# A change to a kernel

A Trainium2 kernel in raw Bass. Each change is traced through the code before it is run; then its result is given, and at the end why.

## The inputs

From the reference program:

~~~python
D_MODEL = 1024
BATCH = 1
SEQ = 512
DEPTH = 1
DEC_BATCH = 8
DEC_SEQ = 16
PAST_LEN = 128
CHUNK = 64
ROPE_THETA = 10000.0
NORM_EPS = 1e-6
NEG_INF = -1e30
Q_BLOCK = 128
MLA_HEADS = 8
MLA_NOPE = 64
MLA_ROPE = 32
MLA_V = 64
MLA_QK = MLA_NOPE + MLA_ROPE
Q_LORA = 384
KV_LORA = 256
MLA_SCALE = MLA_QK ** -0.5
SWA_HEADS = 8
SWA_KV_HEADS = 2
SWA_GROUP = SWA_HEADS // SWA_KV_HEADS
SWA_HEAD_DIM = 64
WINDOW = 128
WINDOW_CHUNKS = WINDOW // CHUNK
BAND = (WINDOW_CHUNKS + 1) * CHUNK
SWA_BUF = WINDOW
SWA_SCALE = SWA_HEAD_DIM ** -0.5
N_BRANCH = 2
BRANCH_WIDTH = MLA_HEADS * MLA_V
D_FF = -(-8 * D_MODEL // (3 * 256)) * 256
IN_SPLITS = (Q_LORA, KV_LORA, MLA_ROPE,
             SWA_HEADS * SWA_HEAD_DIM, SWA_KV_HEADS * SWA_HEAD_DIM, SWA_KV_HEADS * SWA_HEAD_DIM,
             N_BRANCH * D_MODEL)
IN_WIDTH = sum(IN_SPLITS)
kernel_name = "chunk_causal_mla_swa_gated_hybrid_step"
_drawn_inputs = setup_inputs
def setup_inputs(seed: int = 0) -> dict:
    key = jax.random.key(seed)
    ks = jax.random.split(key, 24)
    f32 = jnp.float32
    def nrm(k, shape, scale=1.0):
        return jax.random.normal(k, shape, f32) * scale
    def gain(k, dim):
        return 1.0 + 0.1 * jax.random.normal(k, (DEPTH, dim), f32)
    return {
        "x_prompt": nrm(ks[0], (BATCH, SEQ, D_MODEL)),
        "x_sample": nrm(ks[1], (DEC_BATCH, DEC_SEQ, D_MODEL)),
        "cache_mla_ckv": nrm(ks[2], (DEPTH, DEC_BATCH, PAST_LEN, KV_LORA)),
        "cache_mla_kpe": nrm(ks[3], (DEPTH, DEC_BATCH, PAST_LEN, MLA_ROPE)),
        "cache_swa_k": nrm(ks[4], (DEPTH, DEC_BATCH, SWA_BUF, SWA_KV_HEADS, SWA_HEAD_DIM)),
        "cache_swa_v": nrm(ks[5], (DEPTH, DEC_BATCH, SWA_BUF, SWA_KV_HEADS, SWA_HEAD_DIM)),
        "g_pre_mix": gain(ks[6], D_MODEL),
        "w_in": nrm(ks[7], (DEPTH, D_MODEL, IN_WIDTH), D_MODEL ** -0.5),
        "g_q": gain(ks[8], Q_LORA),
        "w_uq": nrm(ks[9], (DEPTH, Q_LORA, MLA_HEADS * MLA_QK), Q_LORA ** -0.5),
        "g_kv": gain(ks[10], KV_LORA),
        "w_ukv": nrm(ks[11], (DEPTH, KV_LORA, MLA_HEADS, MLA_NOPE + MLA_V), KV_LORA ** -0.5),
        "swa_sinks": nrm(ks[12], (DEPTH, SWA_HEADS)),
        "w_branch": nrm(ks[13], (DEPTH, N_BRANCH, BRANCH_WIDTH, D_MODEL), BRANCH_WIDTH ** -0.5),
        "w_out": nrm(ks[14], (DEPTH, D_MODEL, D_MODEL), D_MODEL ** -0.5),
        "g_post_mix": gain(ks[15], D_MODEL),
        "g_pre_ffn": gain(ks[16], D_MODEL),
        "w_gate_up": nrm(ks[17], (DEPTH, D_MODEL, 2 * D_FF), D_MODEL ** -0.5),
        "w_down": nrm(ks[18], (DEPTH, D_FF, D_MODEL), D_FF ** -0.5),
        "g_post_ffn": gain(ks[19], D_MODEL),
    }
def setup_inputs(seed=0):
    import zlib
    import numpy as np
    out = dict(_drawn_inputs(seed))
    spreads = {}
    factors = {'swa_sinks': 8.0}
    for name, (base, spread) in spreads.items():
        noise = np.random.default_rng([zlib.crc32(name.encode()), seed]).standard_normal(out[name].shape)
        drawn = base * np.exp(spread * noise) if base else spread * noise
        out[name] = __import__('jax').numpy.asarray(drawn.astype(out[name].dtype))
    for name, factor in factors.items():
        out[name] = (out[name] * factor).astype(out[name].dtype)
    return out
~~~

## The kernel

This version passes the check below. Parts that the changes do not touch are left out, as marked.

~~~python
from contextlib import ExitStack
import numpy as np
import concourse.bass as bass
from concourse import mybir
F32 = mybir.dt.float32
F32R = mybir.dt.float32r
BF16 = mybir.dt.bfloat16
ALU = mybir.AluOpType
ACT = mybir.ActivationFunctionType
AX_X = mybir.AxisListType.X
P = 128
D = 1024
SEQ = 512
STREAMS = 8
FRAMES = 16
PAST = 128
CHUNK = 64
TOK = SEQ + STREAMS * FRAMES
TILES = TOK // P
HALF = TOK // 2
KD = D // P
HEADS = 8
NOPE, ROPE, VDIM = 64, 32, 64
QK = NOPE + ROPE
QL, KVL = 384, 256
HD = 64
KV_HEADS = 2
MIX_COLS = 1440
IN_CHUNK = 480
DFF = 2816
KF = DFF // P
EPS = 1e-6
MLA_SCALE = QK ** -0.5
SWA_SCALE = HD ** -0.5
KEYS = PAST + FRAMES
C_KV, C_PE, C_QS, C_KS, C_VS = QL, QL + KVL, QL + KVL + ROPE, 1184, 1312
IN0, G0, G1, BR0, WO0, GU0, DN0 = 0, 12, 20, 28, 36, 44, 88
SLOTS = DN0 + KF
TURNS = [(kind, t) for t in range(TILES) for kind in ("qlat", "ckv", "qs")]
# ... lines 40 to 61 stand in the diff
    if kind == "ckv":
        return "dve"
    if kind == "qs":
        return "act"
    return "act" if n % 2 else "dve"
def job_counts():
    act = dve = 0
    out = []
    for kind, n in JOBS:
        who = job_engine(kind, n)
        act += who != "dve"
        dve += who != "act"
        out.append((act, dve))
    return out
JOB_COUNTS = job_counts()
NCH = SEQ // CHUNK
UNITS = []
for n in range(4):
    UNITS += [("mla_s", n, 0), ("mla_p", 3, n)]
for n in range(4):
    UNITS += [("mla_p", 2, n), ("swa_s", n, 0)]
for n in range(4):
    UNITS += [("mla_p", 1, n), ("mla_p", 0, n)]
NU = len(UNITS)
def group_key(unit):
    return unit[0], 0 if unit[0] == "swa_s" else unit[1]
KEYS_IN_ORDER = [group_key(u) for u in UNITS]
FIRST_OF = [KEYS_IN_ORDER.index(KEYS_IN_ORDER[n]) == n for n in range(NU)]
LAST_OF = [KEYS_IN_ORDER[n] not in KEYS_IN_ORDER[n + 1:] for n in range(NU)]
ENDED = [KEYS_IN_ORDER[n] for n in range(NU) if LAST_OF[n]]
GROUP = [ENDED.index(key) for key in KEYS_IN_ORDER]
NGROUPS = len(ENDED)
GROUP_KIND = {g: key[0] for g, key in enumerate(ENDED)}
# ... lines 95 to 175 left out
def rope_tables():
    half = HD // 2
    inv = np.float32(10000.0) ** (-np.arange(half, dtype=np.float32) / np.float32(half))
    pos = np.concatenate([np.arange(SEQ), PAST + np.arange(STREAMS * FRAMES) % FRAMES]).astype(np.float32)
# ... lines 180 to 183 left out
def build_layer(nc, x_prompt, x_sample, cache_mla_ckv, cache_mla_kpe, cache_swa_k, cache_swa_v,
# ... lines 185 to 249 left out
    h_part = {(half, part): area(f"h_part{half}{part}", [P, 4, HALF], 10240 + 1280 * (2 * half + part))
              for half in range(2) for part in range(2)}
# ... lines 252 to 269 left out
    qs_Ts = area("qs_Ts", [P, STREAMS, 4, FRAMES], 29728)
# ... lines 271 to 279 left out
    ckv_Ta = area("ckv_Ta", [P, 2, STREAMS, KEYS], 37536)
    kpe_Ta = area("kpe_Ta", [P, STREAMS, KEYS], 39840)
    k_Ta = area("k_Ta", [P, STREAMS, KEYS], 40992)
    c_kpe = area("c_kpe", [P, STREAMS, ROPE], 42144)
    c_v = area("c_v", [P, STREAMS, P], 42400)
    c_ckv = area("c_ckv", [P, STREAMS, KVL], 15360)
    ckv_new = area("ckv_new", [P, STREAMS, KVL], 17408)
    c_k = area("c_k", [P, STREAMS, P], 19456)
    q_T = area("q_T", [P, HEADS, SEQ], 0)
    q_Ts = area("q_Ts", [P, STREAMS, HEADS, FRAMES], 4096)
    k_T = area("k_T", [P, HEADS, SEQ], 5120)
    v_new = area("v_new", [P, STREAMS, P], 9216)
    v_p = area("v_p", [P, 4, SEQ], 20480)
    qabs = area("qabs", [P, 2, STREAMS, HEADS, FRAMES], 22528)
# ... lines 294 to 296 left out
    qs_Tz = area("qs_Tz", [P, STREAMS, 2, 4, FRAMES], 33440)
# ... lines 298 to 300 left out
    os_lo = area("os_lo", [P, 4, TOK], 12800, F32R)
# ... lines 302 to 354 left out
    with ExitStack() as ctx:
        ps = ctx.enter_context(nc.psum_tensor("ps", [P, 8, 512], F32))
# ... lines 357 to 386 left out
        ct_full, ct_rdy, cv_done, co_hi, co_lo = (sem(n) for n in ("ct_full", "ct_rdy", "cv_done", "co_hi", "co_lo"))
# ... lines 388 to 418 left out
        def job_emptied(eng, j):
            who = job_engine(*JOBS[j])
            act, dve = JOB_COUNTS[j]
            if who == "act":
                eng.wait_ge(job_act, act)
            else:
                eng.wait_ge(job_dve, dve)
        def job_scale(kind):
            return {"qs": SWA_SCALE, "q": MLA_SCALE}.get(kind, 1.0)
        def job_index(kind, n):
            return JOBS.index((kind, n))
        def rope_out(eng, base, x1v, x2v, cosv, sinv, ta, tb, tc, td, outs):
# ... lines 431 to 435 left out
            for part, x1o, x2o in outs:
                eng.tensor_tensor(x1o, part(ta), part(tb), ALU.subtract).then_inc(pool_step, 1)
                eng.tensor_tensor(x2o, part(tc), part(td), ALU.add).then_inc(pool_step, 1)
# ... lines 439 to 442 left out
        def job_copies(kind, n, bank):
# ... lines 444 to 447 left out
            if kind == "qs":
                if n == 4:
                    return [(qs_Ts[:], bank.rearrange("p (i b t) -> p b i t", i=4, b=STREAMS))]
                return [(qs_T[:, 2 * n:2 * n + 2], bank.rearrange("p (i c n) -> p c i n", i=4, c=2))]
            if kind == "uq":
                t, half = divmod(n, 2)
                return [(q_t[:, t, 4 * half:4 * half + 4, :], bank[:, 0:384].rearrange("p (h n) -> p h n", h=4))]
            if kind == "q":
                t, half = divmod(n, 2)
                h4 = slice(4 * half, 4 * half + 4)
                if t == 4:
                    return [(q_Ts[0:QK, :, h4, :], bank[0:QK, :].rearrange("p (h b t) -> p b h t", h=4, b=STREAMS))]
                return [(q_T[0:QK, h4, t * P:(t + 1) * P], bank[0:QK, :].rearrange("p (h n) -> p h n", h=4))]
            if kind == "cache":
                return [(ckv_Ta[:, :, n, 0:PAST], bank[:, 0:256].rearrange("p (k n) -> p k n", k=2)),
                        (k_Ta[:, n, 0:PAST], bank[:, 256:384]), (kpe_Ta[64:96, n, 0:PAST], bank[0:32, 384:512])]
            if kind == "wuk":
                return [(wuk_T[:, 2 * n:2 * n + 2, :], bank[0:64, :].rearrange("p (h n) -> p h n", h=2))]
            if kind == "qabs":
                ct, half = divmod(n, 2)
                return [(qabs[:, ct, :, 4 * half:4 * half + 4, :],
                         bank.rearrange("p (h b t) -> p b h t", h=4, b=STREAMS))]
            if kind == "kt":
# ... lines 471 to 477 left out
        def o_copies(k, hi):
            kind, a, _ = UNITS[k]
            bank = ps[:, out_bank(GROUP[k]), :]
            o_s = os_hi if hi else os_lo
# ... lines 482 to 491 left out
        def _(sp):
# ... lines 493 to 544 left out
            job_emptied(sp, job_index("uq", 8))
            job_emptied(sp, job_index("uq", 9))
# ... lines 547 to 615 left out
        def _(pool):
# ... lines 617 to 637 left out
            for b in range(STREAMS):
# ... lines 639 to 645 left out
            job_emptied(pool, job_index("uq", 8))
            job_emptied(pool, job_index("uq", 9))
# ... lines 648 to 679 left out
            pool.wait_ge(job_full, job_index("wuk", 3) + 1)
# ... lines 681 to 687 left out
        def _(act):
            def split_hi(r, arrived, to=None):
                act.wait_ge(w_raw[r], arrived)
                act.activation(whi[:, r % 2, :] if to is None else to, raw[:, r, :], ACT.Copy).then_inc(w_hi, 1)
# ... lines 692 to 709 left out
            for t in range(TILES):
                for half in range(2):
                    n = 2 * t + half
                    act.wait_ge(h_tr, n + 1)
                    act.activation(h_hi[:, 4 * half:4 * half + 4, t * P:(t + 1) * P],
                                   ps[:, 5 + n % 3, :].rearrange("p (k n) -> p k n", k=4), ACT.Copy).then_inc(h_hi_rdy, 1)
# ... lines 716 to 730 left out
            def part_sum_hi(i):
                act.wait_ge(hs_sum, i + 1)
                act.activation(hs_hi[:, i], hs_raw[:, i], ACT.Copy).then_inc(hs_hi_rdy, 1)
# ... lines 734 to 742 left out
            def gate_split_hi(m):
# ... lines 744 to 751 left out
                act.activation(gp_hi[kind][:], gate_source(kind, p), ACT.Copy).then_inc(gp_hi_rdy, 1)
            def gate_read(n):
# ... lines 754 to 757 left out
                if kind == "m1":
                    if p:
                        act.wait_ge(g_c11, p)
                    act.activation(g_u1[:], ps[:, bank, 0:HALF], ACT.Copy).then_inc(g_u1_rdy, 1)
                elif kind == "m6":
                    if p >= 2:
                        act.wait_ge(g_c12, p - 1)
                    act.activation(g_u2[p % 2][:], ps[:, bank, 0:HALF], ACT.Copy).then_inc(g_u2_rdy, 1)
                elif kind == "m7":
                    if p:
                        act.wait_ge(g_c22, p)
                    act.activation(g_u3[:], ps[:, bank, 0:HALF], ACT.Copy).then_inc(g_u3_rdy, 1)
                elif kind == "m4":
                    if p >= 2:
                        act.wait_ge(g_st[p % 2][0], 16 * (p // 2))
                    act.activation(g_out_s[p % 2][0][:, HALF:TOK], ps[:, bank, 0:HALF], ACT.Copy).then_inc(g_c21, 1)
# ... lines 774 to 809 left out
            def pt_copy(u):
# ... lines 811 to 820 left out
                act.activation(to, src, ACT.Copy).then_inc(pt_act, 1)
            def o_evac(u):
                act.wait_ge(pv_done, u + 1)
                for dst, src in o_copies(u, True):
                    ins = act.activation(dst, src, ACT.Copy)
                ins.then_inc(o_hi, 1)
            def job(j):
                kind, n = JOBS[j]
                bank = ps[:, job_bank(j), :]
                who = job_engine(kind, n)
                if who == "dve":
                    return
                act.wait_ge(job_full, j + 1)
                if kind == "qlat":
                    act.activation(ql_hi[:, :, n * P:(n + 1) * P], bank[:, 0:384].rearrange("p (k n) -> p k n", k=3),
                                   ACT.Copy).then_inc(job_act, 1)
                else:
                    copies = job_copies(kind, n, bank)
                    for dst, src in copies:
                        ins = act.activation(dst, src, ACT.Copy, scale=job_scale(kind))
                    ins.then_inc(job_act, 1)
            for j in range(JOBS1 + len(AHEAD)):
                job(j)
            def chunk_exps(c):
                n, _, e0, d0 = swa_keys(c)
                at0 = d0 if c % 2 == 0 else 1 + d0
                act.wait_ge(c_nm, c + 1)
                for b in range(4):
                    s = 4 * (c % 2) + b
                    p0 = SWA_PLACE * (b % 2) + e0
                    act.activation(probs_s[:, s, at0:at0 + n + 1], ps[:, 4 + b // 2, p0:p0 + n + 1], ACT.Exp,
                                   bias=nm_c[:, s:s + 1], accum_out=sum_c[:, s:s + 1]).then_inc(c_exp, 1)
            def chunk_pt(c):
                act.wait_ge(ct_full, c + 1)
                if c:
                    act.wait_ge(cv_done, c)
                i0 = swa_tiles(c)[0][0]
                for g in range(2):
                    act.activation(pt_s[:, 2 * g:2 * g + 2, i0:2, :],
                                   ps[:, 2 + g, :].rearrange("p (b i n) -> p b i n", b=2, i=2)[:, :, i0:2, :],
                                   ACT.Copy).then_inc(ct_rdy, 1)
# ... lines 862 to 868 stand in the diff
                    job(j)
                if c:
                    chunk_out(c - 1)
# ... lines 872 to 883 stand in the diff
                    act.activation(om_hi[:, :, SEQ:TOK], ps[:, VALUE_BANK, :].rearrange("p (h n) -> p h n", h=4),
                                   ACT.Copy).then_inc(lv_hi, 1)
                if i >= 4 and LAST_OF[i - 4]:
                    o_evac(i - 4)
                if i < NU:
                    exps(i)
                if 2 <= i < NU + 2:
                    pt_copy(i - 2)
            with act.Fori(0, 2) as it:
                for j in range(4):
                    act.wait_ge(g_ld[j % 2], it * 32 + 16 * (j // 2 + 1))
                    act.activation(gate_r[:, j % 2], gate_r[:, j % 2], ACT.Sigmoid).then_inc(g_sig, 1)
                    after_slot(BR0, it, j)
                    act.wait_ge(b_sum, it * 4 + (j + 1))
                    act.activation(m_hi[:, bass.ds(it * 4 + j, 1), :].rearrange("p a n -> p (a n)"),
                                   mix_s[:, j % 2, :], ACT.Copy).then_inc(b_hi, 1)
            after_slot(WO0, 0, 0)
            after_slot(WO0, 0, 1)
            act.wait_ge(b_lo, 8)
            for j in range(4):
                split_hi(j, 16 * ((WO0 + 4 + j) // 4 + 1), wo_hi[:, j, :])
            def op_split_hi(m):
                kind, p = PRODUCTS[m]
                if kind in DIFFERENCES:
                    act.wait_ge(op_diff, difference_count(kind, p))
                else:
                    s = pair_slots(p)[kind == "m3"]
                    act.wait_ge(w_raw[s % 4], 16 * (s // 4 + 1))
                if p > 1:
                    act.wait_ge(op_used, product_count(kind, p - 1))
                act.activation(op_parts(kind, p)[0][:], op_source(kind, p), ACT.Copy).then_inc(op_hi_rdy, 1)
            def wo_square(half, t):
                if t < TILES - 1:
# ... lines 917 to 930 left out
            def h2_hi_copies(t):
                act.wait_ge(x1_st[t], 16)
                for half in range(2):
# ... lines 934 to 936 left out
                    act.activation(h2_hi[:, ks, t * P:(t + 1) * P], ps[:, 5 + n % 3, :].rearrange("p (k n) -> p k n", k=4),
                                   ACT.Copy).then_inc(h2_hi_rdy, 1)
                    act.activation(hT[:, 2 * t:2 * t + 2, ks, :], ps[:, 5 + n % 3, :].rearrange("p (k b n) -> p b k n", k=4, b=2),
                                   ACT.Copy).then_inc(h2_raw, 1)
# ... lines 941 to 955 left out
            def read_product(n):
# ... lines 957 to 960 left out
                if kind == "m1":
                    if p > 1:
                        act.wait_ge(c11_rdy, p - 1)
                    act.activation((u1 if p > 1 else u1_1)[:], ps[:, bank, 0:HALF], ACT.Copy).then_inc(u1_rdy, 1)
                elif kind == "m6":
                    if p > 1:
                        act.wait_ge(u_prod, 2 * p - 3)
                    act.activation(u2[p % 2][:], ps[:, bank, 0:HALF], ACT.Copy).then_inc(u2_rdy, 1)
                elif kind == "m7":
                    act.wait_ge(u_prod, 2 * p - 2)
                    act.activation(u3[:], ps[:, bank, 0:HALF], ACT.Copy).then_inc(u3_rdy, 1)
# ... lines 972 to 977 left out
            def sum_hi(i):
                act.wait_ge(sc_sum, i + 1)
                act.activation(sc_hi[:, i], sc_raw[:, i], ACT.Copy).then_inc(sc_hi_rdy, 1)
# ... lines 981 to 994 left out
            def gu_split_hi(u):
                act.wait_ge(u_prod, min(4 * u + 3, 2 * PAIRS - 1))
                act.activation(gu_hi[:, 2 * u:2 * u + 2, :], gu_f[:, 2 * u:2 * u + 2, :], ACT.Copy).then_inc(v_hi, 1)
# ... lines 998 to 1040 left out
        def _(pe):
# ... lines 1042 to 1106 left out
            for chunk in (1, 2):
                def z_bank_free(t):
                    if 5 * chunk + t >= 8:
                        pe.wait_ge(bank_empty, 5 * chunk + t - 7)
                for j in range(4):
                    tall(4 * chunk + j + 1, j % 2, IN_CHUNK, h_hi, h_lo, 2 * j, KD - 1, z_bank_free, z_mm, 5 * chunk)
# ... lines 1113 to 1120 left out
                if kind == "m1":
                    pe.wait_ge(g_c21, p - 1) if p >= 2 else pe.wait_ge(bank_empty, 10 + 5 * p)
                elif kind == "m2" and p >= 2:
                    pe.wait_ge(g_c11, p - 1)
                elif kind == "m5" and p >= 2:
                    pe.wait_ge(g_c12, p - 1)
                elif kind == "m6":
                    pe.wait_ge(g_u1_rdy, p + 1)
                elif kind == "m7":
                    pe.wait_ge(g_u2_rdy, p + 1)
                elif kind == "m4":
                    pe.wait_ge(g_u3_rdy, p + 1)
                elif kind == "m3":
                    pe.wait_ge(g_c22, p + 1)
                if p == 0 and i is not None:
                    pe.wait_ge(hs_lo_rdy, i + 1)
                for k in range(4):
                    w = slice(k * P, (k + 1) * P)
                    if left is None:
                        right = (hs_hi[:, i, k, :], hs_lo[:, i, k, :])
                    else:
                        cols = slice(left[1], left[1] + HALF)
                        right = (h_hi[:, left[0] + k, cols], h_lo[:, left[0] + k, cols])
                    ins = mm3(ps[:, bank, 0:HALF], (gp_hi[kind][:, w], gp_lo[kind][:, w]), right, first and k == 0, k == 3,
                              first)
                ins.then_inc(gp_used, 1)
            for n in range(NG):
                gate_product(n)
            def job(j):
                kind, n = JOBS[j]
                bank = ps[:, job_bank(j), :]
                if j in (2, 3):
                    pe.wait_ge(g_c21, GATE_PAIRS - 3 + j)
# ... lines 1154 to 1161 stand in the diff
                        ins = pe.transpose(bank[:, i * P:(i + 1) * P], z[:, n, i * P:(i + 1) * P], ident[:])
                elif kind == "ckv":
                    for i, c0 in enumerate((C_KV, C_KV + P, C_KS)):
                        pe.transpose(bank[:, i * P:(i + 1) * P], z[:, n, c0:c0 + P], ident[:])
                    ins = pe.transpose(bank[0:32, 384:512], z[:, n, C_PE:C_QS], ident[:])
                elif kind == "qs":
                    for i in range(4):
                        c0 = C_QS + i * P
                        ins = pe.transpose(bank[:, i * P:(i + 1) * P], z[:, n, c0:c0 + P], ident[:])
                elif kind == "uq":
                    t, half = divmod(n, 2)
                    job_emptied(pe, job_index("qlat", t))
                    if n == 0:
                        pe.wait_ge(wuq_rdy, 1)
                        pe.wait_ge(v_s_rdy, 1)
                        pe.wait_ge(z_st, 16 * 24)
                    rows = slice(t * P, (t + 1) * P)
                    cols = slice(384 * half, 384 * half + 384)
                    for k in range(3):
                        ins = mm3(bank[:, 0:384], (ql_hi[:, k, rows], ql_lo[:, k, rows]),
                                  (wuq_hi[:, k, cols], wuq_lo[:, k, cols]), k == 0, k == 2)
                elif kind == "q":
                    t, half = divmod(n, 2)
                    if n == 0:
                        pe.wait_ge(pool_step, Q_ROTATED)
                    for i in range(4):
                        ins = pe.transpose(bank[0:QK, i * P:(i + 1) * P], q_t[:, t, 4 * half + i, :], ident[:])
                elif kind == "cache":
                    pe.wait_ge(cache_in, 16 * 4)
                    pe.wait_ge(pool_step, Q_ROTATED)
                    for i in range(2):
                        pe.transpose(bank[:, i * P:(i + 1) * P], c_ckv[:, n, i * P:(i + 1) * P], ident[:])
                    pe.transpose(bank[:, 256:384], c_k[:, n, :], ident[:])
                    ins = pe.transpose(bank[0:32, 384:512], c_kpe[:, n, :], ident[:])
                elif kind == "wuk":
# ... lines 1197 to 1201 left out
                elif kind == "qabs":
                    ct, half = divmod(n, 2)
                    if n == 0:
                        for i in range(4):
                            job_emptied(pe, job_index("wuk", i))
                        job_emptied(pe, job_index("q", 8))
                        job_emptied(pe, job_index("q", 9))
# ... lines 1209 to 1212 left out
                elif kind == "kt":
# ... lines 1214 to 1223 left out
            def scores(u):
# ... lines 1225 to 1231 left out
                for c in range(2):
# ... lines 1233 to 1239 left out
                    elif kind == "mla_s":
                        for ct in range(2):
                            pe.matmul(out[:, 0:KEYS], qabs[:, ct, n, :, :], ckv_Ta[:, ct, n, :], start=(ct == 0), stop=False)
# ... lines 1243 to 1286 left out
                                                start=(i == 0), stop=(i == 1))
                else:
                    for i in range(a + 1):
                        for c in range(2):
                            h = 2 * b + c
                            ins = pe.matmul(bank[64 * c:64 * c + 64, b * P:(b + 1) * P], v_p[:, i, 64 * h:64 * h + 64],
                                            pt[:, c, i * P:(i + 1) * P], start=(i == 0), stop=(i == a))
                ins.then_inc(pv_done, 1)
            pe.wait_ge(z_rot, Z_ROTATED)
            pe.wait_ge(z_norm, 2 * TILES)
            for j in range(JOBS1 + len(AHEAD)):
                job(j)
            pe.wait_ge(v_s_rdy, 1)
            pe.wait_ge(probs_rdy, 6)
            def chunk_scores(c):
                n, k0, _, _ = swa_keys(c)
                if c:
                    pe.wait_ge(c_exp, 4 * c)
                for jp in range(2):
                    for g in range(2):
                        rows = slice(64 * g, 64 * g + 64)
                        p0 = SWA_PLACE * jp + k0
                        ins = pe.matmul(ps[:, 4 + g, p0:p0 + n], qs_T[rows, c, 2 * jp:2 * jp + 2, :],
                                        ks_T[rows, (c + 1) * CHUNK - n:(c + 1) * CHUNK], start=True, stop=True)
                ins.then_inc(c_full, 1)
            def chunk_turn(c):
                pe.wait_ge(c_norm, c + 1)
                if c:
                    pe.wait_ge(ct_rdy, 2 * c)
                for b in range(4):
                    for i, _ in swa_tiles(c):
                        ins = pe.transpose(ps[:, 2 + b // 2, 256 * (b % 2) + P * i:256 * (b % 2) + P * (i + 1)],
                                           probs_s[:, 4 * (c % 2) + b, 1 + P * i:1 + P * (i + 1)], ident[:])
# ... lines 1320 to 1332 stand in the diff
            for c in range(NCH):
                chunk_scores(c)
                for j in chunk_jobs(c, 0):
                    job(j)
                if c:
                    chunk_values(c - 1)
# ... lines 1339 to 1347 stand in the diff
                job_emptied(pe, j)
            pe.wait_ge(kpe_rdy, 1)
            pe.wait_ge(mask_in, 32)
            pe.wait_ge(tails_rdy, 4)
            pe.wait_ge(q_pad, 4)
            pe.wait_ge(new_in, 32)
            def latent_values():
                pe.wait_ge(o_hi, 4)
                pe.wait_ge(s_exp, 2 * NU)
                for h in range(0, HEADS, 2):
                    for ct in range(2):
                        for c in range(2):
                            ins = pe.matmul(ps[64 * c:64 * c + 64, VALUE_BANK, (h // 2) * P:(h // 2 + 1) * P],
                                            w_uv[:, ct, h + c, :], olat[:, ct, h + c, :], start=(ct == 0), stop=(ct == 1))
                ins.then_inc(lv_done, 1)
            def first_branch(k0, k1):
                wide(0, os_hi, os_lo, (2, 3), k0, k1, 4, 4)
            for i in range(NU):
                if i == 1:
                    job_emptied(pe, len(JOBS) - 2)
                    job_emptied(pe, len(JOBS) - 1)
                scores(i)
                if i >= 2:
                    turn(i - 2)
                if i >= 3:
                    outputs(i - 3)
            pe.wait_ge(w_lo, BRC + 1)
            pe.wait_ge(o_lo, lo_groups(ENDED.index(("swa_s", 0)) + 1))
            pe.wait_ge(s_exp, 2 * NU - 2)
            first_branch(0, 1)
            turn(NU - 2)
            outputs(NU - 3)
            latent_values()
# ... lines 1381 to 1385 left out
            for m in range(8):
                b = 4 * (m % 2)
                if m:
                    pe.wait_ge(w_lo, BRC + m + 1)
                    wide(m % 2, os_hi, os_lo, (b + 2, b + 3), 0, 4, 4, 4)
# ... lines 1391 to 1507 left out
        def _(dve):
# ... lines 1509 to 1540 left out
            def z_out(chunk):
                for t in range(TILES):
                    if t < TILES - 1:
                        dve.wait_ge(z_mm, 4 * chunk + t + 1)
                    else:
                        dve.wait_ge(w_used, 4 * (chunk + 1))
                    dve.tensor_copy(z[:, t, chunk * IN_CHUNK:(chunk + 1) * IN_CHUNK],
                                    ps[:, (5 * chunk + t) % 8, 0:IN_CHUNK]).then_inc(bank_empty, 1)
            z_out(0)
            def h_add(half, part):
                own = slice(4 * part, 4 * part + 4), slice(HALF * half, HALF * half + HALF)
                dve.tensor_tensor(h_part[half, part][:], h_hi[:, own[0], own[1]].bitcast(F32),
                                  h_lo[:, own[0], own[1]].bitcast(F32), ALU.add).then_inc(hs_part, 1)
# ... lines 1554 to 1599 left out
            def gate_read(n):
                kind, p = GATE_PRODUCTS[n]
                _, b_q, b_r = GATE_BANKS[p % 2]
                own = g_out_s[p % 2]
                if kind == "m2":
# ... lines 1605 to 1608 left out
                    dve.tensor_tensor(own[0][:, 0:HALF], ps[:, b_q, 0:HALF], g_u1[:], ALU.add).then_inc(g_c11, 1)
                elif kind == "m7":
# ... lines 1611 to 1614 left out
                    dve.tensor_tensor(own[1][:, HALF:TOK], ps[:, b_r, 0:HALF], g_u3[:], ALU.add).then_inc(g_c22, 1)
                elif kind == "m3":
                    dve.wait_ge(gp_used, n + 1)
                    dve.wait_ge(g_u2_rdy, p + 1)
                    dve.tensor_tensor(own[1][:, 0:HALF], ps[:, b_r, 0:HALF], g_u2[p % 2][:], ALU.add).then_inc(g_c12, 1)
            def rope_products(t):
                qk = z[:, t, C_QS:C_VS].rearrange("p (h d) -> p h d", d=HD)
                cos_b = cos_t[:, t, :].unsqueeze(1).to_broadcast([P, 10, 32])
                sin_b = sin_t[:, t, :].unsqueeze(1).to_broadcast([P, 10, 32])
                if t:
                    dve.wait_ge(z_rot, ROPE_STEPS * t)
                for to, x, factor in ((rope_a, qk[:, :, 0:32], cos_b), (rope_b, qk[:, :, 32:64], sin_b),
                                      (rope_c, qk[:, :, 32:64], cos_b), (rope_d, qk[:, :, 0:32], sin_b)):
                    dve.tensor_tensor(to[:], x, factor, ALU.mult).then_inc(z_rot, 1)
            def rope_sums(t):
                pairs = z[:, t, C_QS:C_KS].rearrange("p (i g d) -> p i g d", i=4, g=2)
                keys = z[:, t, C_KS:C_VS].rearrange("p (h d) -> p h d", d=HD)
                dve.wait_ge(z_rot, ROPE_STEPS * t + 4)
                for heads, to in ((slice(0, 4), pairs[:, :, 0, :]), (slice(4, 8), pairs[:, :, 1, :]), (slice(8, 10), keys)):
                    dve.tensor_tensor(to[:, :, 0:32], rope_a[:, heads], rope_b[:, heads], ALU.subtract).then_inc(z_rot, 1)
                    dve.tensor_tensor(to[:, :, 32:64], rope_c[:, heads], rope_d[:, heads], ALU.add).then_inc(z_rot, 1)
# ... lines 1636 to 1638 left out
            def key_rope_products():
                cos_k, sin_k = cos_t[:, :, 0:32:2], sin_t[:, :, 0:32:2]
                dve.wait_ge(z_rot, ROPE_STEPS * TILES)
                for to, x, factor in ((pe_part[0], pe_v[:, :, 0:16], cos_k), (pe_part[1], pe_v[:, :, 16:32], sin_k),
                                      (pe_part[2], pe_v[:, :, 16:32], cos_k), (pe_part[3], pe_v[:, :, 0:16], sin_k)):
                    dve.tensor_tensor(to, x, factor, ALU.mult).then_inc(z_rot, 1)
            def key_rope_sums():
                dve.wait_ge(z_rot, ROPE_STEPS * TILES + 4)
                dve.tensor_tensor(pe_v[:, :, 0:16], pe_part[0], pe_part[1], ALU.subtract).then_inc(z_rot, 1)
                dve.tensor_tensor(pe_v[:, :, 16:32], pe_part[2], pe_part[3], ALU.add).then_inc(z_rot, 1)
            def z_normalise(k):
                i, t = divmod(k, TILES)
                lo, width, g_b = ((0, QL, gq_b), (QL, KVL, gkv_b))[i]
                if t == 0:
                    dve.wait_ge(z_sd, i + 1)
                    dve.reciprocal(r_z[:, i, 0:TILES], sd_z[:, i, 0:TILES]).then_inc(z_rs, 1)
                    dve.wait_ge(z_rs, i + 1)
                dve.scalar_tensor_tensor(out=z[:, t, lo:lo + width], in0=z[:, t, lo:lo + width],
                                         scalar=r_z[:, i, t:t + 1], in1=g_b[:],
                                         op0=ALU.mult, op1=ALU.mult).then_inc(z_norm, 1)
            gate_difference("m5", 0)
            for m in range(3):
                gate_split_lo(m)
            z_out(2)
            dve.wait_ge(bank_empty, 15)
            dve.wait_ge(tab_in, 16 * 4)
            gate_difference("m6", 0)
            gate_split_lo(3)
            gate_difference("m7", 0)
            gate_split_lo(4)
            for n in range(NG):
                gate_read(n)
                if n + LEAD + 1 < NG and GATE_PRODUCTS[n + LEAD + 1][0] in DIFFERENCES:
# ... lines 1672 to 1687 stand in the diff
                dve.wait_ge(s_full, u + 1)
                dve.tensor_reduce(nm_c[:, col:col + 2], ps[:, b0:b0 + 2, 0:nk], AX_X, ALU.max, negate=True).then_inc(s_nm, 1)
            def normalise(u):
                nk = unit_keys(u)
                of_prompt, slot = probs_place(u)
                cols = slice(2 * (u % 4), 2 * (u % 4) + 2)
                to = (probs if of_prompt else probs_m)[:, 2 * slot:2 * slot + 2, 0:nk]
                dve.wait_ge(s_exp, 2 * u + 2)
                dve.reciprocal(inv_c[:, cols], sum_c[:, cols]).then_inc(s_inv, 1)
                dve.wait_ge(s_inv, u + 1)
                dve.tensor_tensor(to, to, inv_c[:, cols].unsqueeze(2).to_broadcast([P, 2, nk]), ALU.mult).then_inc(s_norm, 1)
            def pt_copy(u):
                w = unit_width(u)
                if turned_by(u) == "act":
                    return
                dve.wait_ge(pt_full, u + 1)
                if u >= 2:
                    dve.wait_ge(pv_done, u - 1)
                if turned_by(u) == "both":
                    to, src = (probs_T[:, u % 2, w:2 * w], ps[:, 5, 0:w])
                else:
                    to, src = (probs_T[:, u % 2, 0:2 * w], ps[:, turn_banks(u)[0], 0:2 * w])
                dve.tensor_copy(to, src).then_inc(pt_dve, 1)
            def o_evac(u):
                g = GROUP[u]
                if GROUP_KIND[g] == "mla_s":
                    return
                dve.wait_ge(o_hi, g + 1)
                for (dst, src), (hi_part, _) in zip(o_copies(u, False), o_copies(u, True)):
                    ins = dve.tensor_tensor(dst, src, hi_part.bitcast(F32), ALU.subtract)
                ins.then_inc(o_lo, 1)
            def job(j):
                kind, n = JOBS[j]
                bank = ps[:, job_bank(j), :]
                who = job_engine(kind, n)
                if who == "act":
                    return
                if kind == "qlat":
                    dve.wait_ge(job_act, JOB_COUNTS[j][0])
                    c = slice(n * P, (n + 1) * P)
                    dve.tensor_tensor(ql_lo[:, :, c], bank[:, 0:384].rearrange("p (k n) -> p k n", k=3),
                                      ql_hi[:, :, c].bitcast(F32), ALU.subtract).then_inc(job_dve, 1)
                    return
                dve.wait_ge(job_full, j + 1)
                for dst, src in job_copies(kind, n, bank):
                    if kind == "q":
                        ins = dve.tensor_scalar(dst, src, job_scale(kind), None, ALU.mult)
                    else:
                        ins = dve.tensor_copy(dst, src)
                ins.then_inc(job_dve, 1)
            for m in range(2):
                dve.wait_ge(g_st[0][m], 16 * (GATE_PAIRS // 2))
            for j in range(JOBS1):
                job(j)
            dve.wait_ge(job_full, JOBS1)
            dve.wait_ge(v_s_rdy, 1)
            dve.wait_ge(z_st, 16 * 24)
            dve.memset(probs_s[:, 0:4, 193:257], 0.0).then_inc(probs_rdy, 1)
            dve.memset(probs_s[:, 4:8, 1:65], 0.0).then_inc(probs_rdy, 1)
            dve.wait_ge(sink_in, 16)
            dve.wait_ge(job_act, JOB_COUNTS[JOBS1 - 1][0])
            dve.wait_ge(job_dve, JOB_COUNTS[JOBS1 - 1][1])
            for u in range(2):
                rows = slice(CHUNK * u, CHUNK * (u + 1))
                for at0 in SWA_SINK:
                    dve.tensor_copy(ps[rows, 4:6, at0:at0 + SWA_PLACE + 1:SWA_PLACE],
                                    sink_b[rows, u:HEADS:2].rearrange("p (g c) -> p g c", g=KV_HEADS)).then_inc(probs_rdy, 1)
            for j in range(JOBS1, JOBS1 + len(AHEAD)):
                job(j)
            for m in range(2):
                dve.wait_ge(g_st[1][m], 16 * (GATE_PAIRS // 2))
            def chunk_max(c):
                n, _, e0, _ = swa_keys(c)
                s = 4 * (c % 2)
                dve.wait_ge(c_full, c + 1)
                dve.tensor_reduce(nm_c[:, s:s + 4], ps[:, 4:6, :].rearrange("p g (j x) -> p g j x", j=2)[:, :, :, e0:e0 + n + 1],
                                  AX_X, ALU.max, negate=True).then_inc(c_nm, 1)
            def chunk_normalise(c):
                n, _, _, d0 = swa_keys(c)
                s = slice(4 * (c % 2), 4 * (c % 2) + 4)
                dve.wait_ge(c_exp, 4 * c + 4)
                dve.reciprocal(inv_c[:, s], sum_c[:, s]).then_inc(c_inv, 1)
                dve.wait_ge(c_inv, c + 1)
                dve.tensor_tensor(probs_s[:, s, 1 + d0:1 + d0 + n], probs_s[:, s, 1 + d0:1 + d0 + n],
                                  inv_c[:, s].unsqueeze(2).to_broadcast([P, 4, n]), ALU.mult).then_inc(c_norm, 1)
# ... lines 1773 to 1779 stand in the diff
                for j in chunk_jobs(c, 0):
                    job(j)
# ... lines 1782 to 1794 stand in the diff
                    dve.tensor_tensor(om_lo[:, :, SEQ:TOK], ps[:, VALUE_BANK, :].rearrange("p (h n) -> p h n", h=4),
                                      om_hi[:, :, SEQ:TOK].bitcast(F32), ALU.subtract).then_inc(lv_lo, 1)
                if i < NU:
                    row_max(i)
                if 1 <= i < NU + 1:
                    normalise(i - 1)
                if 2 <= i < NU + 2:
                    pt_copy(i - 2)
                if i >= 4 and LAST_OF[i - 4]:
                    o_evac(i - 4)
            with dve.Fori(0, 2) as it:
                for j in range(4):
                    m = it * 4 + j
                    dve.wait_ge(w_used, it * 4 + (BRC + j + 1))
                    dve.wait_ge(g_sig, it * 4 + (j + 1))
                    for b, to in enumerate((mix_a, mix_b)):
                        bank = 4 * (j % 2) + 2 * b
                        dve.tensor_tensor(to[:].rearrange("p (n c) -> p n c", n=2), ps[:, bank:bank + 2, 0:HALF],
                                          gate_r[:, j % 2, b, :].rearrange("p (n c) -> p n c", n=2),
                                          ALU.mult).then_inc(b_prod, 1)
                    dve.wait_ge(b_prod, it * 8 + 2 * (j + 1))
                    dve.tensor_tensor(mix_s[:, j % 2, :], mix_a[:], mix_b[:], ALU.add).then_inc(b_sum, 1)
                    after_slot(BR0, it, j)
                    dve.wait_ge(b_hi, it * 4 + (j + 1))
                    dve.tensor_tensor(m_lo[:, bass.ds(m, 1), :].rearrange("p a n -> p (a n)"), mix_s[:, j % 2, :],
                                      m_hi[:, bass.ds(m, 1), :].rearrange("p a n -> p (a n)").bitcast(F32),
                                      ALU.subtract).then_inc(b_lo, 1)
            after_slot(WO0, 0, 0)
            after_slot(WO0, 0, 1)
            for j in range(4):
                split_lo(WOC + 4 + j + 1, j, wo_hi, wo_lo, j)
            dve.wait_ge(wo_in, 16 * (TILES + 2))
            def op_split_lo(m):
# ... lines 1828 to 1890 left out
            def rows_at(half, part):
                return hT[:, 5 * half:5 * half + 5, 4 * part:4 * part + 4, :]
# ... lines 1893 to 1993 left out
_OUTS = [(1, SEQ, D), (STREAMS, FRAMES, D), (1, 1, SEQ, KVL), (1, 1, SEQ, ROPE), (1, 1, PAST, KV_HEADS, HD),
         (1, 1, PAST, KV_HEADS, HD), (1, STREAMS, FRAMES, KVL), (1, STREAMS, FRAMES, ROPE),
         (1, STREAMS, PAST, KV_HEADS, HD), (1, STREAMS, PAST, KV_HEADS, HD)]
# ... lines 1997 to 2010 left out
~~~

## The check

Each version is built for the chip and then run in the instruction-level simulator with its race detector on. The run must end, and the outputs must be finite and agree with the reference within bounds. A version can fail by a data race, a semaphore race, a deadlock, NaN or inf, wrong values, a read of memory that it has not written, or a refusal by the build. The simulator fills memory that was never written with NaN and refuses most reads of bytes that still belong to an earlier tile. The race detector takes semaphore waits and drains, with what follows from them, as order. Queue order serves between TensorE's matmuls and transposes, except in the row-tile case below; on another engine it does not order a compute instruction's write after an earlier compute instruction's read, whatever the distance. It also counts as data races, when nothing orders them, two engines on one PSUM bank and 32-partition quadrant, reads included; two matmuls from different row tiles of one tiling mode into one bank and quadrant; and two Pool instructions in which different Q7 cores both read or both write the same 16 partitions, the cores being counted from each operand's start partition. A wait on an engine's compute instruction covers its earlier compute instructions. Most reads of SBUF or PSUM bytes last written under another tensor's name are refused, padding included.

## Change 1, to the kernel above

~~~diff
--- before.py
+++ after.py
@@ -40,22 +40,23 @@
 JOBS1 = len(TURNS)
 AHEAD = [("uq", 0), ("uq", 1)]
 CHUNK_JOBS = [
-    ([("uq", 2)], [("uq", 3), ("uq", 4)], []),
-    ([("uq", 5)], [("uq", 6), ("uq", 7)], []),
-    ([("uq", 8)], [("uq", 9), ("kt", 0)], []),
-    ([("kt", 1)], [("kt", 2), ("kt", 3)], []),
-    ([("wuk", n) for n in range(4)], [("cache", b) for b in range(STREAMS)], []),
-    ([("q", n) for n in range(4)], [("q", n) for n in range(4, 10)], []),
-    ([("v", 0)], [("v", 1), ("qabs", 0)], []),
-    ([("qabs", 1), ("qabs", 2)], [("qabs", 3), ("v", 2)], [("v", 3)]),
+    ([("uq", 2)], [("uq", 3), ("uq", 4)]),
+    ([("uq", 5)], [("uq", 6), ("uq", 7)]),
+    ([("uq", 8)], [("uq", 9), ("kt", 0)]),
+    ([("kt", 1), ("wuk", 0), ("wuk", 1)], [("kt", 2), ("wuk", 2), ("wuk", 3)]),
+    ([("q", 0), ("q", 1), ("kt", 3)], [("q", n) for n in range(2, 7)]),
+    ([("q", n) for n in range(7, 10)] + [("cache", 0)], [("v", 0), ("cache", 1), ("cache", 2), ("cache", 3)]),
+    ([("cache", 4), ("v", 1)], [("cache", 5), ("qabs", 0), ("cache", 6), ("cache", 7)]),
+    ([("qabs", 1), ("qabs", 2)], [("v", 2), ("qabs", 3)]),
 ]
-JOBS = TURNS + AHEAD + [job for chunk in CHUNK_JOBS for part in chunk for job in part]
+BEHIND = [("v", 3)]
+JOBS = TURNS + AHEAD + [job for chunk in CHUNK_JOBS for part in chunk for job in part] + BEHIND
 def chunk_jobs(c, part):
     at0 = JOBS1 + len(AHEAD) + sum(len(jobs) for chunk in CHUNK_JOBS[:c] for jobs in chunk)
     at0 += sum(len(jobs) for jobs in CHUNK_JOBS[c][:part])
     return range(at0, at0 + len(CHUNK_JOBS[c][part]))
 def job_bank(j):
-    return 4 + (j + 1) % 4 if j < JOBS1 else (j - JOBS1) % 2
+    return 4 + (j + 1) % 4 if j < JOBS1 else (0, 1, 7)[(j - JOBS1) % 3]
 def job_engine(kind, n):
     if kind == "qlat":
         return "both"
@@ -862,7 +863,7 @@
             def chunk_out(c):
                 act.wait_ge(cv_done, c + 1)
                 act.activation(os_hi[:, :, c * CHUNK:(c + 1) * CHUNK],
-                               ps[:, 6 + c % 2, 0:256].rearrange("p (j n) -> p j n", j=4), ACT.Copy).then_inc(co_hi, 1)
+                               ps[:, 6, 0:256].rearrange("p (j n) -> p j n", j=4), ACT.Copy).then_inc(co_hi, 1)
             for c in range(NCH):
                 chunk_exps(c)
                 for j in chunk_jobs(c, 0):
@@ -872,12 +873,12 @@
                 for j in chunk_jobs(c, 1):
                     job(j)
                 chunk_pt(c)
-                for j in chunk_jobs(c, 2):
-                    job(j)
                 if c == 1:
                     split_hi(0, 16 * (BR0 // 4 + 1))
                     split_hi(1, 16 * (BR0 // 4 + 1))
             chunk_out(NCH - 1)
+            for j in range(len(JOBS) - len(BEHIND), len(JOBS)):
+                job(j)
             for i in range(NU + 4):
                 if i == NU + 2:
                     act.wait_ge(lv_done, 1)
@@ -1154,8 +1155,10 @@
                     pe.wait_ge(g_c12, GATE_PAIRS - 3 + j)
                 elif 4 <= j < JOBS1:
                     job_emptied(pe, j - 4)
-                elif j >= JOBS1 + 2:
-                    job_emptied(pe, j - 2)
+                elif j == JOBS1 + 2:
+                    job_emptied(pe, JOBS1 - 1)
+                elif j > JOBS1 + 2:
+                    job_emptied(pe, j - 3)
                 c = slice(n * P, (n + 1) * P)
                 if kind == "qlat":
                     for i in range(3):
@@ -1320,13 +1323,13 @@
                 ins.then_inc(ct_full, 1)
             def chunk_values(c):
                 pe.wait_ge(ct_rdy, 2 * c + 2)
-                if c >= 2:
-                    pe.wait_ge(co_lo, c - 1)
+                if c:
+                    pe.wait_ge(co_lo, c)
                 tiles = swa_tiles(c)
                 for g in range(2):
                     for i, kt in tiles:
                         for u in range(2):
-                            ins = pe.matmul(ps[64 * u:64 * u + 64, 6 + c % 2, P * g:P * (g + 1)],
+                            ins = pe.matmul(ps[64 * u:64 * u + 64, 6, P * g:P * (g + 1)],
                                             v_s[:, kt, 64 * g:64 * g + 64], pt_s[:, 2 * g:2 * g + 2, i, 64 * u:64 * u + 64],
                                             start=(i == tiles[0][0]), stop=(i == 1))
                 ins.then_inc(cv_done, 1)
@@ -1339,9 +1342,9 @@
                 for j in chunk_jobs(c, 1):
                     job(j)
                 chunk_turn(c)
-                for j in chunk_jobs(c, 2):
-                    job(j)
             chunk_values(NCH - 1)
+            for j in range(len(JOBS) - len(BEHIND), len(JOBS)):
+                job(j)
             pe.wait_ge(co_hi, NCH)
             pe.wait_ge(co_lo, NCH)
             for j in range(len(JOBS) - 6, len(JOBS) - 2):
@@ -1672,16 +1675,16 @@
                     gate_difference(*GATE_PRODUCTS[n + LEAD + 1])
                 if n + LEAD < NG:
                     gate_split_lo(n + LEAD)
-                if n < 5 * TILES and n % 5 == 2:
-                    rope_products(n // 5)
-                elif n < 5 * TILES and n % 5 == 4:
-                    rope_sums(n // 5)
-                if 13 <= n < 13 + 4 * TILES and n % 2:
-                    z_normalise((n - 13) // 2)
-                elif n == 34:
+                if n < 8 * TILES and n % 8 == 2:
+                    rope_products(n // 8)
+                elif n < 8 * TILES and n % 8 == 6:
+                    rope_sums(n // 8)
+                elif n == 8 * TILES + 2:
                     key_rope_products()
-                elif n == 36:
+                elif n == 8 * TILES + 4:
                     key_rope_sums()
+                if 12 <= n < 12 + 6 * TILES and n % 3 == 0:
+                    z_normalise((n - 12) // 3)
             def row_max(u):
                 nk, b0 = unit_keys(u), score_bank(u)
                 col = 2 * (u % 4)
@@ -1773,7 +1776,7 @@
             def chunk_out(c):
                 dve.wait_ge(co_hi, c + 1)
                 own = slice(c * CHUNK, (c + 1) * CHUNK)
-                dve.tensor_tensor(os_lo[:, :, own], ps[:, 6 + c % 2, 0:256].rearrange("p (j n) -> p j n", j=4),
+                dve.tensor_tensor(os_lo[:, :, own], ps[:, 6, 0:256].rearrange("p (j n) -> p j n", j=4),
                                   os_hi[:, :, own].bitcast(F32), ALU.subtract).then_inc(co_lo, 1)
             for c in range(NCH):
                 chunk_max(c)
@@ -1782,13 +1785,14 @@
                 chunk_normalise(c)
                 if c:
                     chunk_out(c - 1)
-                for part in (1, 2):
-                    for j in chunk_jobs(c, part):
-                        job(j)
+                for j in chunk_jobs(c, 1):
+                    job(j)
                 if c == 1:
                     split_lo(BRC + 1, 0)
                     split_lo(BRC + 2, 1)
             chunk_out(NCH - 1)
+            for j in range(len(JOBS) - len(BEHIND), len(JOBS)):
+                job(j)
             for i in range(NU + 4):
                 if i == NU + 2:
                     dve.wait_ge(lv_hi, 1)
~~~

### Trace

1. Diff in order.
 - `CHUNK_JOBS` goes from three parts to two. `wuk` moves to chunk 3, `kt 3` behind `q 0`, `q 1`, and the `cache` jobs behind `q`. `("v", 3)` becomes `BEHIND`.
 - `job_bank` rotates (0, 1, 7) instead of (0, 1).
 - ACT: `chunk_out` reads bank 6 only; part 2 goes; `BEHIND` follows `chunk_out(NCH - 1)`.
 - PE: job 17 waits for job 14, later jobs for `j - 3`; `chunk_values` uses bank 6 and waits `co_lo >= c`; the tail moves.
 - DVE: the gate loop respaces rope and norm steps; `chunk_out` uses bank 6; the tail moves.

2. Job list. Chunk sizes are 3, 3, 3, 6, 8, 8, 6, 4, plus 1 behind, so 42. With 15 + 2 in front, 59 jobs. The old sizes 3, 3, 3, 3, 12, 10, 3, 5 also give 42. Each of uq 2..9, kt 0..3, wuk 0..3, cache 0..7, q 0..9, v 0..3, qabs 0..3 occurs once. `JOB_COUNTS` and `job_index` are rebuilt from the new list, and all three engines walk it in the same order.

3. Bank reuse. Job 14 has bank 4 + 15 % 4 = 7. Job 15 gets 0, 16 gets 1, 17 gets 7, and 17 waits for `JOBS1 - 1` = 14. Job 18 gets bank 0 and waits for 15. Job 37 has 22 % 3 = 1, and job 34 has 19 % 3 = 1. Job 58 has 43 % 3 = 1 and waits for 55, also bank 1. Every reuse is covered.

4. Bank 6. `chunk_values(0)` has no `co_lo` wait, as in the old code, where it used bank 6 too. `chunk_values(1)` waits `co_lo >= 1`, given by DVE `chunk_out(0)`, whose own wait on `co_hi` covers the ACT read. The last waits `co_lo >= 7`. Can that hang? PE reaches values(c-1) in turn c and needs `chunk_out(c-2)`, which ACT and DVE run in turn c-1 behind values(c-2), already issued. No cycle. Bank 7 is no longer touched by the values, so the jobs own it.

5. Tail. PE issues values(7), then job 58 (`v 3`, odd, ACT). ACT runs `chunk_out(7)`, then the job; DVE skips it. Before the units PE waits for jobs 53..56, now cache 7, qabs 1, qabs 2, v 2. Is `qabs 3` (57) ready for `scores(0)`, an `mla_s` unit that reads `qabs[:, ct, n, :, :]`? It is evacuated by ACT in chunk 7 part 1, ahead of `chunk_out(7)`, whose increment PE takes with `co_hi >= 8`; a wait on a compute instruction covers the engine's earlier compute instructions. `qabs 0` is DVE work ahead of `co_lo` = 8. Banks 0 and 1 of jobs 57 and 58 are waited for at i == 1, the same two banks as in the old list. This closes.

6. DVE gate loop. Rope products fall at n = 2, 10, 18, 26, 34 and sums at 6, 14, 22, 30, 38; key products at 42, sums at 44. Normalisation falls at n = 12, 15, ..., 39, ten calls for k = 0..9, which is `2 * TILES`. G0 = 12 to BR0 = 28 gives sixteen slots, hence eight pairs of seven products, 56 > 44. Waits on `z_rot` stay at `ROPE_STEPS * t`, in order. The first `z_sd` wait moves from 13 to 12, the second from 23 to 27. At n = 12 `gate_split_lo(12 + LEAD)` is already issued, so ACT can progress. The SP waits are left out.

7. Dependencies among moved jobs. `q 0` waits `Q_ROTATED`; `uq 9` is emptied in chunk 2, so Pool can rotate before chunk 4. `cache` has the same wait. `qabs 0` in chunk 6 needs wuk and q 8, 9, evacuated by chunks 3 and 5. Printed areas: c_ckv 15360 to 17408, c_k to 20480, v_p 20480 to 22528, qabs to 24576, q_T and q_Ts 0 to 5120, k_T 5120 to 9216. Putting q, v and qabs in front of cache overwrites none of the cache sources.

8. Which releases hang on job order? The Pool stream keeps `pool.wait_ge(job_full, job_index("wuk", 3) + 1)`. `job_full` is PE completion, not evacuation, so this wait exists to let Pool touch something that PE has finished reading. In the old list `wuk 3` came behind `kt 0..3`, so one wait covered both the key products and the wuk transposes. Now `wuk 3` is last in chunk 3, index 15 + 2 + 9 + 5 = 31, and `kt 3` is index 34. The wait for 32 leaves `kt 3` uncovered.

9. Is there time for the overlap? PE issues q 0 (32) with a wait for `Q_ROTATED`, then q 1, then kt 3. Pool's rotation stands in front of its wuk wait, and by then wuk 3 is complete, since PE issued it in chunk 3. As far as the printed lines show, Pool could therefore pass the wait as PE starts q 0, and its next instructions could run beside kt 3 or in front of it. No printed line orders them.

10. What would be shared? `wuk` transposes the key half of `w_ukv` per head, and `kt` multiplies that same key half with the prompt latents, so the natural buffer freed at this wait is the one kt 3 reads. `qs_Tz`, [P, 8, 2, 4, 16], is 1024 words, exactly the size of that half (2 x 8 x 64), as is `v_new`; Pool supplies padded queries (`q_pad`). A write there while kt 3 reads would be unordered. The Pool lines behind the wait and the weight areas are left out, so the overlay is an inference from the purpose of the wait. A second exposure is similar: q 0 and q 1 now write `q_T` at 0 in front of kt 3's reads, and the old contents there are not printed either.

11. Weighing. The bank rotation, bank 6, the tail and the gate loop close on printed lines. The open place is the Pool release tied to wuk 3, which no longer stands for the end of the kt reads. The forecast is an unordered Pool write against the PE read of `kt 3`, reported as a data race. If the freed buffer is not read by kt, the riskiest new access is `scores(0)` on `qabs 3`, closed by `pe.wait_ge(co_hi, NCH)`.

Verdict before the run: it fails with a data race (chance of passing: 38 in 100).

### Result

The version passed the check. It also gave the right result on a Trainium2 chip.

## Why change 1 passed

A near version failed with a data race:

~~~text
PsumBankConflict: PSUM bank conflict (core 0): PE WRITE(ps) and the earlier DVE READ(ps) both use PSUM bank 6, partitions 0-31, and nothing orders them: the earlier instruction is DVE instruction #276 and engine PE is only synchronized with DVE instructions through #275.
Prior Instruction I-8917 : DVE TensorTensor wait:S[co_hi]>=1 out=[dt.float32r@os_lo_156_set:[[2560, 128], [640, 4], [1, 64]]] in=[dt.float32@ps_set+3072:[[4096, 128], [1, 256]], dt.float32@os_hi_155_set:[[2560, 128], [640, 4], [1, 64]]] op=AluOpType.subtract  update:S[co_lo]++1
[cut]
~~~

From that version to this one:

~~~diff
--- before.py
+++ after.py
@@ -863,8 +863,6 @@
             def chunk_out(c):
                 act.wait_ge(cv_done, c + 1)
-                if c:
-                    act.wait_ge(co_lo, c)
                 act.activation(os_hi[:, :, c * CHUNK:(c + 1) * CHUNK],
-                               ps[:, 6, 256 * (c % 2):256 * (c % 2) + 256].rearrange("p (j n) -> p j n", j=4), ACT.Copy).then_inc(co_hi, 1)
+                               ps[:, 6, 0:256].rearrange("p (j n) -> p j n", j=4), ACT.Copy).then_inc(co_hi, 1)
             for c in range(NCH):
                 chunk_exps(c)
@@ -1326,11 +1324,11 @@
             def chunk_values(c):
                 pe.wait_ge(ct_rdy, 2 * c + 2)
-                if c >= 2:
-                    pe.wait_ge(co_lo, c - 1)
+                if c:
+                    pe.wait_ge(co_lo, c)
                 tiles = swa_tiles(c)
                 for g in range(2):
                     for i, kt in tiles:
                         for u in range(2):
-                            ins = pe.matmul(ps[64 * u:64 * u + 64, 6, 256 * (c % 2) + P * g:256 * (c % 2) + P * (g + 1)],
+                            ins = pe.matmul(ps[64 * u:64 * u + 64, 6, P * g:P * (g + 1)],
                                             v_s[:, kt, 64 * g:64 * g + 64], pt_s[:, 2 * g:2 * g + 2, i, 64 * u:64 * u + 64],
                                             start=(i == tiles[0][0]), stop=(i == 1))
@@ -1779,5 +1777,5 @@
                 dve.wait_ge(co_hi, c + 1)
                 own = slice(c * CHUNK, (c + 1) * CHUNK)
-                dve.tensor_tensor(os_lo[:, :, own], ps[:, 6, 256 * (c % 2):256 * (c % 2) + 256].rearrange("p (j n) -> p j n", j=4),
+                dve.tensor_tensor(os_lo[:, :, own], ps[:, 6, 0:256].rearrange("p (j n) -> p j n", j=4),
                                   os_hi[:, :, own].bitcast(F32), ALU.subtract).then_inc(co_lo, 1)
             for c in range(NCH):
~~~

The easiest place to break was PSUM bank 6. The passing kernel alternated `6 + c % 2`, so `if c >= 2: pe.wait_ge(co_lo, c - 1)` was enough: the values of chunk 1 went to bank 7. Now bank 7 belongs to the job rotation `(0, 1, 7)` and every chunk's values use bank 6. `if c: pe.wait_ge(co_lo, c)` keeps this right: DVE's subtraction for chunk c - 1 is complete before PE writes chunk c, and its own `co_hi` wait covers the ACT read.

The near version gave the chunks alternate 256-column halves of bank 6 but kept the old wait, so the values of chunk 1 had no `co_lo` wait. Its message names DVE's read of `ps_set+3072` (6 x 512, the first half) behind `wait:S[co_hi]>=1`, which is `chunk_out(0)`. The PE write is likely a matmul of `chunk_values(1)`; the message does not print its columns. The deciding rule is in the stated check and in the Trainium skill's "PSUM — Partial Sum Buffer": two engines conflict by bank and 32-partition quadrant, even on disjoint columns. The extra `co_lo` wait on ACT first comes in `chunk_out(1)`, after its `cv_done` wait for the values of chunk 1, so it could not order that PE write after DVE's read. The near version on a chip: not run.

The new job banks close too, through `job_emptied(pe, j - 3)` and `JOBS1 - 1` for job 17.

The trace in hindsight. Step 9 missed a wait in the lines left out. Step 8 said of `pool.wait_ge(job_full, job_index("wuk", 3) + 1)` that it "exists to let Pool touch something that PE has finished reading", and then made it guard `kt 3` as well. The indices are right (wuk 3 is 31, kt 3 is 34), and the wait for 32 leaves `kt 3` uncovered, but in the lines left out Pool first waits for `cv_done >= NCH`, which PE reaches only behind `kt 3`. Step 10 chose a victim because sizes matched at 1024 words; equal size alone does not show an overlap. The printed areas that it named, `qs_Tz` at 33440 and `v_new` at 9216, were not shown to share bytes with anything that kt 3 reads; in the lines left out `qs_Tz` lies on `w_uk`, which kt 3 reads, and Pool writes it only behind that `cv_done` wait. The printed code offered an unproved possibility, which step 11 nevertheless ranked above the closed checks. The clean run with the race detector shows no such race in this version.

Step 4 found the real risk and closed it correctly. The job counts, banks and gate-loop trips of steps 2, 3, 5 and 6 recount correctly.

To carry over. When a change folds two alternating PSUM banks into one, recount the wait before each reuse as a distance of one, since disjoint columns of a bank do not separate two engines. A wait kept across a reordering of jobs leaves a data race only where an access after it conflicts with one that it no longer covers and nothing else orders the two.
